# A change to a kernel

A Trainium2 kernel in raw Bass. Each change is traced through the code before it is run; then its result is given, and at the end why.

## The inputs

From the reference program:

~~~python
D_MODEL = 1024
BATCH = 1
SEQ = 512
DEPTH = 2
GRID_W = 64
CTX_LEN = 256
HEAD_DIM = 128
A_Q_HEADS = 4
A_KV_HEADS = 2
B_Q_HEADS = 4
B_KV_HEADS = 2
A_GROUP = A_Q_HEADS // A_KV_HEADS
B_GROUP = B_Q_HEADS // B_KV_HEADS
A_QW = A_Q_HEADS * HEAD_DIM
A_KVW = A_KV_HEADS * HEAD_DIM
B_QW = B_Q_HEADS * HEAD_DIM
B_KVW = B_KV_HEADS * HEAD_DIM
ATTN_SECTIONS = (A_QW, A_KVW, A_KVW, B_QW, B_KVW, B_KVW)
ATTN_IN = A_QW + 2 * A_KVW + B_QW + 2 * B_KVW
ATTN_MIX = A_QW + B_QW
ATTN_SCALE = HEAD_DIM ** -0.5
Q_BLOCK = 128
WINDOW = 128
ROPE_THETA = 10000.0
ROPE_AXIS_DIM = HEAD_DIM // 2
GLA_HEADS = 4
GLA_KEY_DIM = D_MODEL // 2
GLA_VAL_DIM = D_MODEL
GLA_DK = GLA_KEY_DIM // GLA_HEADS
GLA_DV = GLA_VAL_DIM // GLA_HEADS
GLA_IN = 2 * GLA_KEY_DIM + 2 * GLA_VAL_DIM
GLA_GATE_RANK = 16
GLA_GATE_NORM = 16.0
GLA_CHUNK = 64
D_FF = 2816
CONV_W = 3
N_ATTN_LAYERS = (DEPTH + 1) // 2
N_GLA_LAYERS = DEPTH // 2
DEEPNORM_ALPHA = (2 * DEPTH) ** 0.25
EPS = 1e-6
def setup_inputs(seed: int = 0) -> dict:
    key = jax.random.key(seed)
    ks = jax.random.split(key, 23)
    def nrm(k, shape, scale):
        return jax.random.normal(k, shape, jnp.float32) * scale
    d, f = D_MODEL, D_FF
    na, ng = N_ATTN_LAYERS, N_GLA_LAYERS
    return {
        'x': nrm(ks[0], (BATCH, SEQ, d), 1.0),
        'c': nrm(ks[1], (BATCH, d), 1.0),
        'ctx': nrm(ks[2], (BATCH, CTX_LEN, d), 1.0),
        'c_ctx': nrm(ks[3], (d,), 1.0),
        'ada_w': nrm(ks[4], (DEPTH, d, 6 * d), 0.5 * d ** -0.5),
        'ada_b': nrm(ks[5], (DEPTH, 6 * d), 0.01),
        'ln_g': 1.0 + nrm(ks[6], (DEPTH, 2, d), 0.02),
        'ln_b': nrm(ks[7], (DEPTH, 2, d), 0.02),
        'ffn_w_up': nrm(ks[8], (DEPTH, d, 2 * f), d ** -0.5),
        'ffn_conv_w': nrm(ks[9], (DEPTH, CONV_W, 2 * f), CONV_W ** -0.5),
        'ffn_conv_b': nrm(ks[10], (DEPTH, 2 * f), 0.01),
        'ffn_w_down': nrm(ks[11], (DEPTH, f, d), DEEPNORM_BETA * f ** -0.5),
        'attn_w_in': nrm(ks[12], (na, d, ATTN_IN), d ** -0.5),
        'attn_q_norm': 1.0 + nrm(ks[13], (na, HEAD_DIM), 0.02),
        'attn_k_norm': 1.0 + nrm(ks[14], (na, HEAD_DIM), 0.02),
        'attn_sink': nrm(ks[15], (na, B_Q_HEADS), 0.5),
        'attn_w_out': nrm(ks[16], (na, ATTN_MIX, d), DEEPNORM_BETA * ATTN_MIX ** -0.5),
        'gla_w_in': nrm(ks[17], (ng, d, GLA_IN), d ** -0.5),
        'gla_w_a1': nrm(ks[18], (ng, 2, d, GLA_GATE_RANK), d ** -0.5),
        'gla_w_a2': nrm(ks[19], (ng, 2, GLA_GATE_RANK, GLA_KEY_DIM), GLA_GATE_RANK ** -0.5),
        'gla_b_a': 1.0 + nrm(ks[20], (ng, 2, GLA_KEY_DIM), 0.5),
        'gla_head_norm': 1.0 + nrm(ks[21], (ng, GLA_DV), 0.02),
        'gla_w_out': nrm(ks[22], (ng, GLA_VAL_DIM, d), DEEPNORM_BETA * GLA_VAL_DIM ** -0.5),
    }
def setup_inputs(seed=0):
    import zlib
    import numpy as np
    out = dict(_drawn_inputs(seed))
    spreads = {}
    factors = {'ctx': 4.134,
     'c_ctx': 3.07,
     'ada_b': 8.0,
     'ffn_conv_b': 25.443,
     'attn_q_norm': 8.0,
     'attn_k_norm': 8.0,
     'attn_sink': 64.0,
     'gla_w_a1': 3.751,
     'gla_w_a2': 3.864,
     'gla_b_a': 3.005,
     'gla_head_norm': 46.752}
    for name, (base, spread) in spreads.items():
        noise = np.random.default_rng([zlib.crc32(name.encode()), seed]).standard_normal(out[name].shape)
        drawn = base * np.exp(spread * noise) if base else spread * noise
        out[name] = jnp.asarray(drawn.astype(out[name].dtype))
    for name, factor in factors.items():
        out[name] = (out[name] * factor).astype(out[name].dtype)
    return out
~~~

## The kernel

This version passes the check below. Parts that the changes do not touch are left out, as marked.

~~~python
from contextlib import ExitStack, nullcontext
import concourse.bass as bass
from concourse import mybir
FP32 = mybir.dt.float32
FP32R = mybir.dt.float32r
ALU = mybir.AluOpType
ACT = mybir.ActivationFunctionType
AX = mybir.AxisListType
P = 128
D_MODEL = 1024
KT = D_MODEL // P
LAT = 512
CTX = 256
TOK = LAT + CTX
GRID_W = 64
HEAD_DIM = 128
# ... lines 17 to 20 left out
FT = D_FF // P
FF_GROUPS = (8, 8, 6)
CONV_W = 3
# ... lines 24 to 32 left out
ATTN_COLS = [0, 1, 2, 3, 4, 5, 8, 9, 10, 11, 12, 13, 6, 7, 14, 15]
# ... lines 34 to 45 left out
ADA_TILES = 48
SH1, SC1, G1, SH2, SC2, G2 = range(0, ADA_TILES, KT)
FIRST_PAIRS = [(first + 2 * m) // 2 for m in range(KT // 2) for first in (SH1, SC1)]
# ... lines 49 to 51 left out
VEC = {}
# ... lines 53 to 57 left out
class Order:
    def __init__(self, engine, sem):
        self.engine, self.sem, self.n, self.extra = engine, sem, 0, 0
    def mark(self, instruction):
        instruction.then_inc(self.sem, 1)
        self.n += 1
        return self.n + self.extra
    def wait(self, value=None):
        self.engine.wait_ge(self.sem, self.n + self.extra if value is None else value)
# ... lines 67 to 71 left out
def trunk(nc, x_in, vec_in, rep_in, slabs_in, first_in, ada_in, rope_in, band_in, eye_in, a2_in, level_in, out):
    ctx = ExitStack()
    with ctx:
# ... lines 75 to 83 left out
        h_res = place("h_res", [KT, TOK])
        x_at = top[0]
        x_hi = place("x_hi", [KT, TOK], FP32R)
        x_lo = place("x_lo", [KT, TOK], FP32R)
# ... lines 88 to 95 left out
        ada_w = [place(f"ada_w{j}", [2, KT * P]) for j in range(2)]
# ... lines 97 to 99 left out
        mods = place("mods", [2, ADA_TILES, 2])
        cond = place("cond", [KT, 2])
        cond_rep_at = top[0]
        cond_rep = place("cond_rep", [2, KT * P])
        mean_w = place("mean_w", [1])
        ones = place("ones", [1])
        ada_raw = place("ada_raw", [2, 2, 2])
# ... lines 107 to 113 left out
        def scratch(at, *shapes, dtype=FP32):
            got = []
# ... lines 116 to 149 left out
        both_b = nc.alloc_sbuf_tensor_at("both_b", [P, 2, LAT], FP32, offset=raw_at + 3 * 4 * KT * P)
        k_tok = nc.alloc_sbuf_tensor_at("k_tok", [P, 5, P], FP32, offset=raw_at)
        [level_f], _ = scratch(gla_at, ("level_f", [2 * GLA_LEVELS, P]))
        [chunk_sum, decay], _ = scratch(sums_at, ("chunk_sum", [2, GLA_HEADS, 6]), ("decay", [2, GLA_HEADS, 6]))
        [o_hi2, o_lo2], at = scratch(x_at, ("o_hi2", [KT, LAT]), ("o_lo2", [KT, LAT]), dtype=FP32R)
# ... lines 155 to 161 stand in the diff
                 "probs_done", "turned", "turn_copied", "pv_done", "pv_copied", "o_hi", "residual", "summed",
                 "stat_done", "h_ready", "mod_f", "x_hi_done", "centred", "std_done", "lin_done", "silu_done",
                 "acc_free", "hid_split", "a2_in", "level_in", "level_done", "low_done", "logit_done",
                 "abs_done", "log_done", "ld_done", "diff_done", "fade_done", "both_done", "gram_done",
                 "level_used", "q_diff", "q_exp", "q_done", "k_diff", "k_exp", "k_done", "k_turned",
# ... lines 167 to 170 left out
        sem = {n: ctx.enter_context(nc.semaphore(n)) for n in names}
        raw_in = [ctx.enter_context(nc.semaphore(f"raw_in{j}")) for j in range(4)]
        ada_in_sem = [ctx.enter_context(nc.semaphore(f"ada_in{j}")) for j in range(2)]
        x_loaded = [ctx.enter_context(nc.semaphore(f"x_loaded{j}")) for j in range(KT // 2)]
# ... lines 175 to 180 left out
        def tile_of(n, tokens):
            return h_res[:, bass.ds(n, 1), 0:tokens].rearrange("p a b -> p (a b)")
        def square(h):
            return square_a[:, h % 3, :]
        def col(name, k=0, n=1):
            return vec[:, bass.ds(VEC[name] + k, n)]
        HALVES = ((0, LAT), (LAT, TOK))
        LEVELS = 1 + 2 * GLA_LEVELS
        SCAN = ((4, 5, 0, 1, 2), (5, 4, 3, 2, 1))
# ... lines 190 to 197 stand in the diff
            return pm[3][:, a:b]
        def state_sum(j):
            return (pm[1][:, 256 * j:256 * (j + 1)] if j < 4 else pm[3][:, 0:256])
        def both(m):
            return both_a[:, 0, :] if m % 3 == 2 else both_b[:, m % 3, :]
        def level_bank(n):
            return pm[0][:, 512 * (n % 2):512 * (n % 2) + LAT]
        def segments(b, z, h, src=None):
            m = 1 << b
            v = (cum[:, z, h, 0:LAT] if src is None else src).rearrange("p (n t) -> p n t", t=2 * m)
            mid = m - 1 if z == 0 else m
            return v[:, :, 0:m], v[:, :, m:2 * m], v[:, :, mid:mid + 1].to_broadcast([P, LAT // (2 * m), m])
        def chunks(v):
            return v.rearrange("p (n t) -> p n t", t=GLA_CHUNK)
# ... lines 212 to 218 stand in the diff
                sp.dma_start(raw[slot][:, :], slabs_in[s]).then_inc(raw_in[slot], 16)
            def ada_load(n, slot, taken=None):
                sp.wait_ge(sem["ada_taken"], n - 1 if taken is None else taken)
                sp.dma_start(ada_w[slot][:, :, :].rearrange("p a b -> p (a b)"), ada_in[n]).then_inc(ada_in_sem[slot], 16)
            for m in range(KT // 2):
                for j in (2 * m + 1, 2 * m):
                    sp.dma_start(ada_w[j][:, :, :].rearrange("p a b -> p (a b)"), (first_in[m] if j % 2 == 0 else ada_in[FIRST_PAIRS[j]])).then_inc(
# ... lines 226 to 232 stand in the diff
            for n in range(2):
                ada_load(8 + n, n)
            with sp.Fori(2, 4) as i:
                for u in range(4):
                    slab_load(4 * i + u, u)
                    if u % 2 == 0:
                        ada_load(2 * i + 6 + u // 2, u // 2)
            for u in range(4):
                slab_load(16 + u, u)
            sp.dma_start(eye[:, :], eye_in).then_inc(sem["const_in"], 16)
            sp.dma_start(band[:, :], band_in).then_inc(sem["const_in"], 16)
            for n in range(14, 16):
                ada_load(n, n % 2)
            for u in range(2):
                slab_load(20 + u, u)
# ... lines 248 to 263 left out
            sp.wait_ge(sem["ada_taken"], ADA_TILES)
            sp.dma_start(a2[0:2 * GLA_RANK, :, :], a2_in).then_inc(sem["a2_in"], 16)
# ... lines 266 to 268 left out
            sp.wait_ge(sem["v_copied"], TOK // P + 8)
            sp.dma_start(level_f[:, :, :], level_in).then_inc(sem["level_in"], 16)
            for u in range(3):
                slab_load(4 * 29 + u, u)
            sp.wait_ge(sem["gram_done"], LEVELS * GLA_HEADS)
            slab_load(4 * 29 + 3, 3)
            sp.wait_ge(sem["s_prod"], 2 * GLA_HEADS)
# ... lines 276 to 279 left out
            for n in range(KT):
                sp.wait_ge(sem["h_ready"], 3 * KT + n + 1)
                sp.dma_start(out[:, n, :], h_res[:, n, 0:LAT]).then_inc(sem["out_done"], 16)
            sp.wait_ge(sem["out_done"], 16 * KT)
        @block.tensor
        def _(pe):
            def slab(base, i, u, hi, lo, tokens, tiles=KT, ready=None, value=0):
                s = base + u + i * 4
                slot, out_p = (base + u) % 2, pm[(base + u) % 2]
                pe.wait_ge(sem["split_lo"], s + 1)
                if not (isinstance(s, int) and s < 2):
                    pe.wait_ge(sem["psum_free"], s - 1)
# ... lines 292 to 300 left out
                last.then_inc(sem["slab_done"], 1)
            def first_slabs(base, hi, lo, tokens, tiles, before=None):
                for n, (k, ready, value) in enumerate(tiles):
                    if before is not None:
                        before(n)
                    if n == 0:
                        pe.wait_ge(sem["split_lo"], base + 2)
                        if base > 0:
                            pe.wait_ge(sem["psum_free"], base)
                    pe.wait_ge(ready, value)
                    ks = slice(k * P, (k + 1) * P)
                    for slot in (base % 2, (base + 1) % 2):
# ... lines 313 to 317 left out
                        if n == KT - 1:
                            last.then_inc(sem["slab_done"], 1)
            def modulated(count):
                return [(k, sem["x_ready"], KT * count + k + 1) for k in range(KT)]
            def spread(dst, per_token):
                return pe.matmul(dst, per_token.to_broadcast([P, P]), eye[:, :], start=True, stop=True)
            def stats(c, tokens=TOK):
# ... lines 325 to 327 left out
                    for t in range(tokens // P):
                        last = pe.matmul(pm[2][:, 6 * j + t:6 * j + t + 1], part[:, t * P:(t + 1) * P], mean_w[:, 0:1],
                                         start=True, stop=True)
                last.then_inc(sem["stat_done"], 1)
                for j, ready, where in ((0, sem["mean_done"], spread_m), (2, sem["r_done"], spread_r)):
                    pe.wait_ge(ready, c + 1)
# ... lines 334 to 350 stand in the diff
                        if m < KT // 2:
                            first_shift(m)
            first_slabs(0, x_hi, x_lo, TOK, modulated(0), before=first_pairs)
            def head_squares(h):
                pe.wait_ge(sem["squared"], h + 1)
                for t in range(TOK // P):
                    last = pe.matmul(pm[3][:, 6 * h + t:6 * h + t + 1], square(h)[:, t * P:(t + 1) * P], ones[:, 0:1],
                                     start=True, stop=True)
                last.then_inc(sem["ssq_done"], 1)
            for s in range(2, 8):
                slab(0, 0, s, x_hi, x_lo, TOK)
                head_squares(s - 2)
            with pe.Fori(2, 4) as i:
                for u in range(4):
                    slab(0, i, u, x_hi, x_lo, TOK)
            pe.wait_ge(sem["const_in"], 48)
            pe.wait_ge(sem["psum_free"], N_ATTN_IN)
# ... lines 368 to 471 left out
                    pe.wait_ge(sem["psum_free"], s_v + u + 1 + 4 * i)
# ... lines 473 to 485 left out
            pe.wait_ge(sem["psum_free"], S_GLA_OUT)
# ... lines 487 to 578 left out
        def _(act):
            order = Order(act, sem["act_seq"])
            def split(s, slot):
                act.wait_ge(raw_in[slot % 4], 16 * (s // 4 + 1) if isinstance(s, int) else s)
                act.activation(w_hi[slot % 2][:, :], raw[slot % 4][:, :], ACT.Copy).then_inc(sem["split_hi"], 1)
            def step(base, i, u, evacuate, first=False):
                s = base + u + 4 * i
                act.wait_ge(sem["slab_done"], s + 1)
# ... lines 587 to 589 left out
                if not (isinstance(s, int) and s + 2 >= N_SLABS):
                    act.wait_ge(raw_in[nxt % 4], 16 * (nxt // 4 + 1) + 16 * i)
                    act.activation(w_hi[nxt % 2][:, :], raw[nxt % 4][:, :], ACT.Copy).then_inc(sem["split_hi"], 1)
                if not first:
                    evacuate(s, i, u, pm[(base + u) % 2])
# ... lines 595 to 602 stand in the diff
                    last = act.activation(mod_t[:, n % 4, a:b], h_res[:, n, a:b], ACT.Identity,
                                          bias=shift[:, n, c:c + 1], scale=scale[:, n, c:c + 1])
                last.then_inc(sem["mod_f"], 1)
            def high_part(n, first, tokens):
# ... lines 607 to 616 stand in the diff
                for u in range(4):
                    step(0, i, u, copy_qkv)
            act.wait_ge(sem["ssq_done"], 6)
            act.wait_ge(sem["roped"], 12)
            act.activation(head_r[:, :, :].rearrange("p a b -> p (a b)"), pm[3][:, 0:36], ACT.Sqrt, bias=col("eps"),
                           scale=1.0 / HEAD_DIM).then_inc(sem["std_done"], 1)
# ... lines 623 to 629 left out
            def out_hi(n):
                u = UNITS[n]
                act.wait_ge(sem["pv_done"], n + 1)
                act.activation(x_hi[:, u["out"], u["q0"]:u["q0"] + P], pm[n % 4][:, TOK:TOK + P], ACT.Copy).then_inc(
                    sem["o_hi"], 1)
            def exponentiate(n):
# ... lines 636 to 641 left out
                act.activation(probs[:, n % 2, 0:width], pm[n % 4][:, 0:width], ACT.Exp, bias=r[:, 1:2],
                               scale=unit_scale(u), accum_out=r[:, 2:3]).then_inc(sem["exp_done"], 1)
                if u["sink"] is not None:
                    act.activation(r[:, 3:4], col("sink", u["sink"]), ACT.Exp, bias=r[:, 1:2], scale=-1.0).then_inc(
# ... lines 646 to 655 left out
            def residual_phase(base, layer, part, tokens, norm=None):
                act.wait_ge(sem["ada_taken"], 12 if base == S_ATTN_OUT else 24 * (layer + 1))
                def evacuate(s, i, u, src):
# ... lines 659 to 663 left out
                    for c, (a, b) in enumerate(halves):
                        last = act.activation(tmp[:, u % 2, a:b], src[:, a:b], ACT.Copy,
                                              scale=mods[:, layer, bass.ds(part + n, 1), c])
                    last.then_inc(sem["psum_free"], 1)
# ... lines 668 to 681 left out
            def norm_phase(c, tokens):
                act.wait_ge(sem["var_done"], c + 1)
                n = tokens // P
                act.activation(small[:, 2, 0:n], small[:, 1, 0:n], ACT.Sqrt, bias=col("eps")).then_inc(sem["std2"], 1)
                if c == 3:
                    for n in range(KT):
                        act.wait_ge(sem["centred"], KT * c + n + 1)
                        act.activation(h_res[:, n, 0:tokens], h_res[:, n, 0:tokens], ACT.Identity, bias=col("ln_b", KT * c + n),
                                       scale=col("ln_g", KT * c + n)).then_inc(sem["h_ready"], 1)
# ... lines 691 to 699 left out
            def ffn(base, layer, tokens):
                s0 = base
                done = FT * layer
                for g, tiles in enumerate(FF_GROUPS):
                    with act.Fori(0, tiles // 2) as i:
                        for u in range(4):
                            def evacuate(s, i, u, src):
# ... lines 707 to 711 left out
                                act.activation(acc[:, 0:tokens], src[:, 0:tokens], ACT.Identity,
                                               bias=vec[:, bass.ds(VEC["conv_b"] + 2 * FT * layer + tile, 1)],
                                               scale=vec[:, bass.ds(VEC["conv_w"] + 2 * FT * (CONV_W * layer + 1) + tile, 1)]
                                               ).then_inc(sem["lin_done"], 1)
                                if u % 2 == 1:
                                    act.wait_ge(sem["psum_free"], s)
                                    act.activation(acc_g[:, 0:tokens], acc_g[:, 0:tokens], ACT.Silu).then_inc(
# ... lines 719 to 729 left out
            def take_low(s, i, u, src):
                act.activation(low[0:2 * GLA_RANK, :], src[0:2 * GLA_RANK, 0:TOK], ACT.Copy).then_inc(sem["psum_free"], 1)
                act.wait_ge(sem["psum_free"], s + 1)
                act.sem_inc(sem["low_done"], 1)
            def take_key(s, i, u, src):
                act.activation(gla_k[:, u - 1, :], src[:, 0:TOK], ACT.Copy).then_inc(sem["psum_free"], 1)
# ... lines 736 to 757 left out
                    act.activation(v_turn[:, u % 2, :], src[:, 0:TOK], ACT.Copy).then_inc(sem["psum_free"], 1)
# ... lines 759 to 768 left out
            def take_query(s, i, u, src):
                act.activation(gla_q[:, u, :], src[:, 0:LAT], ACT.Copy, scale=P ** -0.5).then_inc(sem["psum_free"], 1)
            def take_gate(s, i, u, src):
                act.activation(gla_g[:, bass.ds(4 * i + u, 1), :], src[:, 0:LAT].rearrange("p (a b) -> p a b", a=1),
                               ACT.Silu).then_inc(sem["psum_free"], 1)
# ... lines 774 to 779 left out
            act.activation(decay[:, :, :, :].rearrange("p a b c -> p (a b c)"),
                           chunk_sum[:, :, :, :].rearrange("p a b c -> p (a b c)"), ACT.Exp, scale=INV).then_inc(
                sem["decay_done"], 1)
            act.wait_ge(sem["slab_done"], S_GLA_OUT)
            def key_decay(q):
                h = q // 2
                if q % 2 == 0:
                    act.wait_ge(sem["k_diff"], h + 1)
                    src = k_out[:, :]
                else:
                    act.wait_ge(sem["k_turned"], q)
                    src = cum[:, 1, h, :]
                act.activation(k_out[:, :], src, ACT.Exp, scale=INV).then_inc(sem["k_exp"], 1)
            def copy_keys(q):
                act.wait_ge(sem["k_turned"], q + 1)
                if q == 0:
                    act.wait_ge(sem["split_lo"], S_GLA_OUT)
# ... lines 797 to 800 left out
            def query_decay(h):
                act.wait_ge(sem["q_diff"], h + 1)
                act.activation(q_in[0][:, :], cum[:, 0, h, 0:LAT], ACT.Exp, scale=INV)
                act.activation(q_in[1][:, :], q_in[1][:, :], ACT.Exp, scale=INV).then_inc(sem["q_exp"], 1)
            def diagonal(h):
# ... lines 806 to 811 left out
                act.activation(pairs[:, h % 2, :], level_bank(n), ACT.Copy, scale=2.0).then_inc(sem["level_used"], 1)
# ... lines 813 to 818 left out
            def output_std(h):
                act.wait_ge(sem["o_ssq"], h + 1)
                act.activation(small[:, 2, 0:4], pm[1][:, 512:516], ACT.Sqrt, bias=col("eps"), scale=1.0 / (2 * P)).then_inc(
# ... lines 822 to 832 left out
            for h in range(GLA_HEADS):
                for lv in range(LEVELS - 1):
                    m = (LEVELS - 1) * h + lv
                    act.wait_ge(sem["diff_done"], m + 1)
                    act.activation(fade[:, m % 4, :], fade[:, m % 4, :], ACT.Exp, scale=INV).then_inc(sem["fade_done"], 1)
# ... lines 838 to 865 left out
        def _(dve):
            order = Order(dve, sem["dve_seq"])
            def rest(s, nxt, i=0):
                dve.wait_ge(sem["split_hi"], s + 1)
                dve.tensor_tensor(w_lo[nxt % 2][:, :], raw[nxt % 4][:, :], w_hi[nxt % 2][:, :].bitcast(FP32),
                                  ALU.subtract).then_inc(sem["split_lo"], 1)
            def step(base, i, u, evacuate=None, first=False):
# ... lines 873 to 875 left out
                if not (isinstance(s, int) and s + 2 >= N_SLABS):
                    rest(s + 2, base + u + 2)
                if evacuate is not None and not first:
                    evacuate(s, i, u, pm[(base + u) % 2])
            dve.memset(mean_w[:, :], 1.0 / D_MODEL).then_inc(sem["ones_done"], 1)
            dve.memset(ones[:, :], 1.0).then_inc(sem["ones_done"], 1)
            dve.memset(acc_g[:, 0:1], 0.0).then_inc(sem["acc_free"], 1)
            def row_dots(weights, to, junk):
                for half in range(2):
                    w = weights[:, half, :]
                    if half == 1:
                        order.wait(junk_written)
                    junk_written = order.mark(dve.tensor_tensor_reduce(
                        junk[:, :], w, cond_rep[:, 0, :], 1.0, 0.0, ALU.mult, ALU.add, to[:, half, 0:1]))
# ... lines 890 to 899 stand in the diff
                row_dots(ada_w[buffer], ada_raw[:, buffer, :, :], junk)
                take_pair(2 * n, ada_raw[:, buffer, :, :])
# ... lines 902 to 931 stand in the diff
                dve.wait_ge(sem["psum_free"], h + 1)
                if h >= 2:
                    dve.wait_ge(sem["roped"], h - 1)
                if h < 6:
                    g = col("q_norm") if h < N_HEADS else col("k_norm")
                    dve.scalar_tensor_tensor(rope_s[0:64, b, :], z[64:128, :], g[64:128, :], rope[64:128, 1, :],
                                             ALU.mult, ALU.mult)
                    dve.scalar_tensor_tensor(rope_s[64:128, b, :], z[0:64, :], g[0:64, :], rope[0:64, 1, :],
                                             ALU.mult, ALU.mult)
                    dve.scalar_tensor_tensor(rope_c[:, b, :], z, g, rope[:, 0, :], ALU.mult, ALU.mult).then_inc(
                        sem["rope_p"], 1)
                    dve.wait_ge(sem["squared"], h + 1)
                    order.mark(dve.tensor_scalar(qkv[:, h, LAT:TOK], qkv[:, h, LAT:TOK], g, None, ALU.mult))
                else:
                    dve.tensor_tensor(rope_s[0:64, b, :], z[64:128, :], rope[64:128, 1, :], ALU.mult)
                    dve.tensor_tensor(rope_s[64:128, b, :], z[0:64, :], rope[0:64, 1, :], ALU.mult)
                    dve.tensor_tensor(rope_c[:, b, :], z, rope[:, 0, :], ALU.mult).then_inc(sem["rope_p"], 1)
                dve.wait_ge(sem["rope_p"], h + 1)
                dve.tensor_tensor(z, rope_c[:, b, :], rope_s[:, b, :], ALU.add).then_inc(sem["roped"], 1)
# ... lines 951 to 961 left out
            order.wait()
            dve.tensor_scalar(head_r[:, 0:N_HEADS, :], head_r[:, 0:N_HEADS, :], ATTN_SCALE, None, ALU.mult).then_inc(
                sem["rms_done"], 1)
            for h in range(N_KV):
# ... lines 966 to 969 left out
                dve.tensor_tensor(k, k, pm[2 + h][:, 0:TOK], ALU.mult).then_inc(sem["normed"], 1)
            def out_lo(n):
# ... lines 972 to 974 left out
                dve.tensor_tensor(x_lo[:, u["out"], dst], pm[n % 4][:, TOK:TOK + P], x_hi[:, u["out"], dst].bitcast(FP32),
                                  ALU.subtract).then_inc(sem["pv_copied"], 1)
# ... lines 977 to 981 left out
            def shift(n):
# ... lines 983 to 987 left out
                order.wait()
                if u["sink"] is None:
                    dve.tensor_scalar(r[:, 1:2], r[:, 0:1], unit_scale(u), -1.0, ALU.mult, ALU.mult).then_inc(
                        sem["shift_done"], 1)
                else:
                    dve.tensor_scalar(r[:, 1:2], r[:, 0:1], -ATTN_SCALE, col("sink", u["sink"]), ALU.mult, ALU.min).then_inc(
                        sem["shift_done"], 1)
            def normalise(n):
# ... lines 996 to 1000 left out
                if u["sink"] is not None:
                    dve.wait_ge(sem["exp_sink"], sum(x["sink"] is not None for x in UNITS[:n + 1]))
                    order.mark(dve.tensor_tensor(r[:, 5:6], r[:, 2:3], r[:, 3:4], ALU.add))
                    order.wait()
                    total = r[:, 5:6]
                order.mark(dve.reciprocal(r[:, 6:7], total))
                order.wait()
                dve.tensor_scalar(probs[:, n % 2, 0:width], probs[:, n % 2, 0:width], r[:, 6:7], None,
                                  ALU.mult).then_inc(sem["probs_done"], 1)
# ... lines 1010 to 1022 left out
            def residual_phase(base, tokens, scale, norm=None, beside=None, per=0):
                first = done[0]
                if norm is not None:
                    order.mark(dve.memset(sum1[:, 0:tokens], 0.0))
                    order.wait()
                def evacuate(s, i, u, src):
                    n = 4 * i + u
                    dve.wait_ge(sem["psum_free"], s + 1)
                    dve.scalar_tensor_tensor(tile_of(n, tokens), tile_of(n, tokens), scale,
                                             tmp[:, u % 2 if not isinstance(n, int) else n % 2, 0:tokens],
                                             ALU.mult, ALU.add).then_inc(sem["residual"], 1)
                    if norm is not None:
# ... lines 1035 to 1037 left out
                        dve.tensor_tensor(sum1[:, 0:tokens], sum1[:, 0:tokens], tile_of(n, tokens), ALU.add).then_inc(
# ... lines 1039 to 1057 left out
            def fuse(c):
                g, b = col("ln_g", KT * c, KT), col("ln_b", KT * c, KT)
                layer, scale, shift_ = ((0, SC2, SH2), (1, SC1, SH1), (1, SC2, SH2))[c]
                dve.wait_ge(sem["ada_taken"], (20, 48, 48)[c])
# ... lines 1062 to 1096 left out
                    dve.wait_ge(sem["mod_f"], KT * (c + 1) + n + 1)
# ... lines 1098 to 1135 left out
                                last.then_inc(sem["psum_free"], 1)
                                if u % 2 == 1:
                                    dve.wait_ge(sem["psum_free"], s + 1)
# ... lines 1139 to 1162 left out
            def decays(j):
# ... lines 1164 to 1168 left out
                order.wait()
                dve.wait_ge(sem["log_done"], j + 1)
                order.mark(dve.tensor_tensor(clipped[:, :], clipped[:, :], soft[:, j % 2, :], ALU.subtract))
                order.wait()
                order.mark(dve.tensor_tensor_scan(cum[:, z, h, :], restart[:, :], clipped[:, :], 0.0, ALU.mult, ALU.add))
                order.wait()
                last = dve.tensor_copy(chunk_sum[:, z, h, :].unsqueeze(2), chunks(cum[:, z, h, :])[:, :, P - 1:P])
                if z == 1:
                    order.mark(last)
                    order.wait()
# ... lines 1179 to 1191 left out
            dve.wait_ge(sem["psum_free"], S_GLA_OUT)
# ... lines 1193 to 1199 left out
            def level_diff(m):
# ... lines 1201 to 1208 left out
                dve.tensor_tensor(to_right, right, mid, ALU.subtract).then_inc(sem["diff_done"], 1)
            def key_diff(h):
                if h >= 1:
                    dve.wait_ge(sem["k_turned"], 2 * h)
                dve.tensor_tensor(chunks(k_out[:, :]), totals(0, h, 6), chunks(cum[:, 0, h, :]), ALU.subtract).then_inc(
                    sem["k_diff"], 1)
            def scan(q):
# ... lines 1216 to 1219 left out
                for j in range(5):
                    n = 5 * q + j
                    dst, src = state(z, STATE[z][j]), state_sum(j)
                    if j == 0:
                        dve.tensor_copy(dst, src).then_inc(sem["s_done"], 1)
                    else:
                        dve.wait_ge(sem["s_done"], n)
                        c = SCAN[z][j]
                        dve.scalar_tensor_tensor(dst, state(z, STATE[z][j - 1]), decay[:, z, h, c:c + 1], src,
                                                 ALU.mult, ALU.add).then_inc(sem["s_done"], 1)
            def query_diff(h):
                if h >= 1:
                    dve.wait_ge(sem["o_done"], h)
                dve.tensor_tensor(chunks(q_in[1][:, :]), totals(1, h, 4), chunks(cum[:, 1, h, 0:LAT]), ALU.subtract).then_inc(
# ... lines 1234 to 1237 left out
            def scale_output(h):
                dve.wait_ge(sem["o_r_copied"], h + 1)
                for vt in range(2):
                    dve.scalar_tensor_tensor(o_buf[:, vt, :], pm[3][:, 512 * vt:512 * (vt + 1)], col("head_norm", vt),
                                             o_r[:, :], ALU.mult, ALU.mult).then_inc(sem["o_scaled"], 1)
            def output_low(h):
                for vt in range(2):
                    dve.wait_ge(sem["o_hi_done"], 2 * h + vt + 1)
                    dve.tensor_tensor(o_lo2[:, 2 * h + vt, :], o_buf[:, vt, :], o_hi2[:, 2 * h + vt, :].bitcast(FP32),
                                      ALU.subtract).then_inc(sem["o_ready"], 1)
# ... lines 1248 to 1278 left out
            norm_phase(3, LAT)
        @block.gpsimd
        def _(pool):
            order = Order(pool, sem["pool_seq"])
            def low_part(first, tokens):
                for n in range(KT):
# ... lines 1285 to 1291 stand in the diff
                    if s >= 3:
                        pool.wait_ge(sem["ssq_done"], s - 2)
                    pool.tensor_tensor(square(s), qkv[:, s, :], qkv[:, s, :], ALU.mult).then_inc(sem["squared"], 1)
            def sums_phase(c, tokens):
                order.mark(pool.memset(sum2[:, 0:tokens], 0.0))
                order.wait()
                for n in range(KT):
# ... lines 1299 to 1301 left out
                    pool.tensor_tensor(sum2[:, 0:tokens], sum2[:, 0:tokens], sq_t[:, n % 2, 0:tokens],
                                       ALU.add).then_inc(sem["summed"], 1)
# ... lines 1304 to 1308 left out
            pool.wait_ge(sem["psum_free"], S_GLA_OUT)
            def fade_keys(q):
                pool.wait_ge(sem["k_exp"], q + 1)
                pool.tensor_tensor(k_out[:, :], k_out[:, :], gla_k[:, q // 2, :], ALU.mult).then_inc(sem["k_done"], 1)
# ... lines 1313 to 1317 left out
            def gate_output(h):
                for vt in range(2):
                    pool.wait_ge(sem["o_scaled"], 2 * h + vt + 1)
                    pool.tensor_tensor(o_buf[:, vt, :], o_buf[:, vt, :], gla_g[:, 2 * h + vt, :], ALU.mult).then_inc(
# ... lines 1322 to 1375 left out
def _slabs(attn_w_in, attn_w_out, gla_w_in, gla_w_a1, gla_w_out, ffn_w_up, ffn_w_down):
# ... lines 1377 to 1382 left out
    def ffn(layer):
        got, first = [], 0
# ... lines 1385 to 1390 left out
    got = [cut(attn_w_in[0], n) for n in ATTN_COLS] + [cut(attn_w_out[0], n) for n in range(KT)] + ffn(0)
# ... lines 1392 to 1397 left out
def kernel(x, c, ctx, c_ctx, ada_w, ada_b, ln_g, ln_b, ffn_w_up, ffn_conv_w, ffn_conv_b, ffn_w_down,
# ... lines 1399 to 1408 left out
    got = run_bass_kernel_spmd(nc, [arrays], core_ids=[0]).results[0]["out"]
    return np.ascontiguousarray(np.asarray(got).transpose(2, 1, 0).reshape(1, LAT, D_MODEL))
# ... lines 1411 to 1414 left out
def _arrays(np, x, c, ctx, c_ctx, ada_w, ada_b, ln_g, ln_b, ffn_w_up, ffn_conv_w, ffn_conv_b, ffn_w_down,
            attn_w_in, attn_q_norm, attn_k_norm, attn_sink, attn_w_out,
            gla_w_in, gla_w_a1, gla_w_a2, gla_b_a, gla_head_norm, gla_w_out):
    tokens = np.concatenate([x[0], ctx[0]], axis=0)
    cond = np.stack([_columns(c[0]), _columns(c_ctx)], axis=-1).reshape(P, 2 * KT)
    vec = np.concatenate([
        cond, _columns(ada_b), _columns(ln_g), _columns(ln_b), _columns(ffn_conv_w), _columns(ffn_conv_b),
        _columns(attn_q_norm), _columns(attn_k_norm), np.broadcast_to(attn_sink, (P, N_HEADS)),
        _columns(gla_b_a), _columns(gla_head_norm), np.full((P, 1), EPS, np.float32)], axis=1)
# ... lines 1424 to 1430 stand in the diff
    t = np.arange(LAT)
    freq = np.power(np.float32(ROPE_THETA), -np.arange(HEAD_DIM // 4, dtype=np.float32) * 2.0 / (HEAD_DIM // 2))
    freq = freq.astype(np.float32)
    angle = np.concatenate([(t // GRID_W).astype(np.float32)[:, None] * freq,
                            (t % GRID_W).astype(np.float32)[:, None] * freq], axis=-1).T
    rope = np.stack([np.concatenate([np.cos(angle)] * 2), np.concatenate([np.sin(angle), -np.sin(angle)])], axis=1)
    q, k = np.arange(P)[:, None], np.arange(3 * P)[None, :] - P
    band = np.where(np.abs(k - q) <= WINDOW, 0.0, MASKED)
    first, second = np.arange(P)[:, None], np.arange(P)[None, :]
# ... lines 1440 to 1450 left out
~~~

## The check

Each version is built for the chip and then run in the instruction-level simulator with its race detector on. The run must end, and the outputs must be finite and agree with the reference within bounds. A version can fail by a data race, a semaphore race, a deadlock, NaN or inf, wrong values, a read of memory that it has not written, or a refusal by the build. The simulator fills memory that was never written with NaN and refuses most reads of bytes that still belong to an earlier tile. The race detector takes semaphore waits and drains, with what follows from them, as order. Queue order serves between TensorE's matmuls and transposes, except in the row-tile case below; on another engine it does not order a compute instruction's write after an earlier compute instruction's read, whatever the distance. It also counts as data races, when nothing orders them, two engines on one PSUM bank and 32-partition quadrant, reads included; two matmuls from different row tiles of one tiling mode into one bank and quadrant; and two Pool instructions in which different Q7 cores both read or both write the same 16 partitions, the cores being counted from each operand's start partition. A wait on an engine's compute instruction covers its earlier compute instructions. Most reads of SBUF or PSUM bytes last written under another tensor's name are refused, padding included.

## Change 1, to the kernel above

~~~diff
--- before.py
+++ after.py
@@ -155,7 +155,7 @@
         [pairs, fade, both_a, o_r], _ = scratch(
             at, ("pairs", [2, LAT]), ("fade", [4, LAT]), ("both_a", [1, LAT]), ("o_r", [LAT]))
         pm = [ctx.enter_context(nc.psum_tensor(f"pm{j}", [P, 1024], FP32)) for j in range(4)]
-        names = ["split_hi", "split_lo", "slab_done", "psum_free", "ada_done", "ada_taken", "rep_in", "rep_done",
+        names = ["split_hi", "split_lo", "slab_done", "psum_free", "ada_done", "ada_taken", "rep_in", "rep_done", "rep_spread",
                  "vec_in", "const_in", "cond_done", "ones_done", "x_ready",
                  "hid_ready", "act_seq", "dve_seq", "pool_seq", "out_done", "ssq_done", "squared", "normed",
                  "roped", "rope_p", "v_turned", "v_copied", "score_done", "shift_done", "exp_done",
@@ -190,8 +190,8 @@
         STATE = ((3, 0, 1, 2, 3), (0, 3, 2, 1, 0))
         def state(z, c):
             return h_res[:, 4 * z + c, LAT:TOK]
-        def ada_bank(buffer):
-            return pm[2][:, 512 * (buffer % 2):512 * (buffer % 2) + 4]
+        def ada_bank(tile):
+            return pm[2 + tile % 4 // 2][:, 512 * (tile % 2):512 * (tile % 2) + 2]
         def spread_r(a, b):
             return pm[2][:, a:b]
         def spread_m(a, b):
@@ -212,7 +212,7 @@
         @block.sync
         def _(sp):
             sp.dma_start(vec[:, :], vec_in).then_inc(sem["vec_in"], 16)
-            sp.dma_start(cond_rep[:, :, :], rep_in).then_inc(sem["rep_in"], 16)
+            sp.dma_start(cond_rep[0:1, :, :], rep_in).then_inc(sem["rep_in"], 16)
             def slab_load(s, slot):
                 if not (isinstance(s, int) and s < 4):
                     sp.wait_ge(sem["split_lo"], s - 3)
@@ -226,7 +226,11 @@
                         ada_first[j], 16)
                     if j % 2 == 1:
                         sp.dma_start(h_res[:, 2 * m:2 * m + 2, :], x_in[:, 2 * m:2 * m + 2, :]).then_inc(x_loaded[m], 16)
-                slab_load(m, m)
+                if m == 0:
+                    slab_load(0, 0)
+                    slab_load(1, 1)
+            slab_load(2, 2)
+            slab_load(3, 3)
             sp.dma_start(rope[:, :, :], rope_in).then_inc(sem["const_in"], 16)
             for u in range(4):
                 slab_load(4 + u, u)
@@ -334,17 +338,24 @@
                     for t in range(tokens // P):
                         last = spread(where(t * P, (t + 1) * P), small[:, j, t:t + 1])
                     last.then_inc(sem["spread"], 1)
+            pe.wait_ge(sem["ones_done"], 2)
+            pe.wait_ge(sem["rep_in"], 16)
+            for c in range(2):
+                for a in (0, 512):
+                    last = pe.matmul(pm[c][:, a:a + 512], ones[0:1, 0:1].to_broadcast([1, P]), cond_rep[0:1, c, a:a + 512],
+                                     start=True, stop=True)
+                last.then_inc(sem["rep_spread"], 1)
             pe.wait_ge(sem["cond_done"], 1)
             def first_shift(m):
                 pe.wait_ge(ada_first[2 * m], 16)
-                if m >= 2:
-                    pe.wait_ge(sem["ada_taken"], 2 * m - 3)
                 for half in range(2):
+                    if m >= 2:
+                        pe.wait_ge(sem["ada_taken"], 2 * m + half - 3)
                     for k in range(KT):
-                        last = pe.matmul(ada_bank(m)[:, 2 * half:2 * half + 2],
+                        last = pe.matmul(ada_bank(2 * m + half),
                                          ada_w[2 * m][:, half, k * P:(k + 1) * P],
                                          cond[:, k, :], start=(k == 0), stop=(k == KT - 1))
-                last.then_inc(sem["ada_done"], 1)
+                    last.then_inc(sem["ada_done"], 1)
             def first_pairs(k):
                 if k % 2 == 0:
                     for m in ((0, 1) if k == 0 else (k // 2 + 1,)):
@@ -595,8 +606,11 @@
             act.wait_ge(sem["vec_in"], 16)
             act.activation(cond[:, :, :].rearrange("p a b -> p (a b)"), col("cond", 0, 2 * KT), ACT.Silu).then_inc(
                 sem["cond_done"], 1)
-            act.wait_ge(sem["rep_in"], 16)
-            act.activation(cond_rep[:, :, :], cond_rep[:, :, :], ACT.Silu).then_inc(sem["rep_done"], 1)
+            for c in range(2):
+                act.wait_ge(sem["rep_spread"], c + 1)
+                act.activation(cond_rep[:, c, :], pm[c][:, :], ACT.Silu).then_inc(sem["rep_done"], 1)
+            for s in range(2):
+                split(s, s)
             def modulate(n, first, tokens, scale, shift):
                 act.wait_ge(sem["x_ready"], first + n - 3)
                 for c, (a, b) in enumerate(HALVES if tokens == TOK else HALVES[:1]):
@@ -607,10 +621,15 @@
                 act.wait_ge(sem["mod_f"], first + n + 1)
                 act.activation(x_hi[:, n, 0:tokens], mod_t[:, n % 4, 0:tokens], ACT.Copy).then_inc(sem["x_hi_done"], 1)
             for n in range(KT):
+                act.wait_ge(sem["ada_taken"], n + 1)
+                act.wait_ge(x_loaded[n // 2], 16)
+                if n >= 4:
+                    act.wait_ge(sem["x_ready"], n - 3)
+                for c, (a, b) in enumerate(HALVES):
+                    last = act.activation(mod_t[:, n % 4, a:b], h_res[:, n, a:b], ACT.Identity,
+                                          bias=mods[:, 0, SH1 + n, c:c + 1], scale=mods[:, 0, SC1 + n, c:c + 1])
+                last.then_inc(sem["mod_f"], 1)
                 high_part(n, 0, TOK)
-                if n == 1:
-                    for s in range(2):
-                        split(s, s)
             def copy_qkv(s, i, u, src):
                 act.activation(qkv[:, s, :], src[:, 0:TOK], ACT.Copy).then_inc(sem["psum_free"], 1)
             with act.Fori(0, 4) as i:
@@ -890,10 +909,10 @@
                     last = dve.tensor_tensor_reduce(w, w, cond_rep[:, 1, :], 1.0, 0.0, ALU.mult, ALU.add, to[:, half, 1:2])
                 order.mark(last)
                 order.wait()
-            def take_pair(tile, src, scale=False):
+            def take_pair(tile, src):
                 got = mods[:, :, :, :].rearrange("p l n c -> p (l n) c")[:, bass.ds(tile, 2), :]
                 bias = col("ada_b", tile, 2).unsqueeze(2).to_broadcast([P, 2, 2])
-                dve.scalar_tensor_tensor(got, src, 1.0 if scale else 0.0, bias, ALU.add, ALU.add).then_inc(
+                dve.tensor_tensor(got, src, bias, ALU.add).then_inc(
                     sem["ada_taken"], 1)
             def ada_pair(n, buffer, count, junk):
                 dve.wait_ge(ada_in_sem[buffer], 16 * count)
@@ -902,30 +921,40 @@
             dve.wait_ge(sem["vec_in"], 16)
             dve.tensor_scalar(col("sink", 0, N_HEADS), col("sink", 0, N_HEADS), -1.0, None, ALU.mult).then_inc(
                 sem["sink_done"], 1)
-            dve.wait_ge(sem["cond_done"], 1)
-            dve.wait_ge(sem["rep_done"], 1)
-            for n in range(KT):
-                m = n // 2
-                if n % 2 == 0:
+            dve.wait_ge(sem["rep_done"], 2)
+            def first_scale(m, half):
+                w, to = ada_w[2 * m + 1][:, half, :], ada_raw[:, m % 2, half, :]
+                if half == 0:
                     dve.wait_ge(ada_first[2 * m + 1], 16)
-                    row_dots(ada_w[2 * m + 1], ada_raw[:, m % 2, :, :], junk_a)
-                    if m == 1:
-                        for s in range(2):
-                            rest(s, s)
-                    dve.wait_ge(sem["ada_done"], m + 1)
-                    take_pair(2 * FIRST_PAIRS[n], ada_bank(m).rearrange("p (a b) -> p a b", b=2))
-                else:
-                    take_pair(2 * FIRST_PAIRS[n], ada_raw[:, m % 2, :, :], scale=True)
-                if n % 2 == 1:
-                    dve.wait_ge(sem["ada_taken"], n + 1)
-                    dve.wait_ge(x_loaded[n // 2], 16)
-                    for m in (n - 1, n):
-                        if m >= 4:
-                            dve.wait_ge(sem["x_ready"], m - 3)
-                        for c, (a, b) in enumerate(HALVES):
-                            last = dve.tensor_scalar(mod_t[:, m % 4, a:b], h_res[:, m, a:b], mods[:, 0, SC1 + m, c:c + 1],
-                                                     mods[:, 0, SH1 + m, c:c + 1], ALU.mult, ALU.add)
-                        last.then_inc(sem["mod_f"], 1)
+                if m > 0 or half == 1:
+                    order.wait()
+                order.mark(dve.tensor_tensor_reduce(junk_a[:, :], w, cond_rep[:, 0, :], 1.0, 0.0, ALU.mult, ALU.add,
+                                                    to[:, 0:1]))
+                order.mark(dve.tensor_tensor_reduce(w, w, cond_rep[:, 1, :], 1.0, 0.0, ALU.mult, ALU.add, to[:, 1:2]))
+            def take_first(n):
+                m, half = n // 2, n % 2
+                order.wait()
+                dve.wait_ge(sem["ada_done"], n + 1)
+                dve.tensor_scalar(mods[:, 0, SH1 + n, :], ada_bank(n), col("ada_b", SH1 + n),
+                                  None, ALU.add)
+                dve.tensor_scalar(mods[:, 0, SC1 + n, :], ada_raw[:, m % 2, half, :], col("ada_b", SC1 + n), 1.0,
+                                  ALU.add, ALU.add).then_inc(sem["ada_taken"], 1)
+            def first_low(n):
+                dve.wait_ge(sem["x_hi_done"], n + 1)
+                dve.tensor_tensor(x_lo[:, n, :], mod_t[:, n % 4, :], x_hi[:, n, :].bitcast(FP32),
+                                  ALU.subtract).then_inc(sem["x_ready"], 1)
+            for m in range(KT // 2):
+                for half in range(2):
+                    first_scale(m, half)
+                    if m > 0:
+                        first_low(2 * m - 2 + half)
+                if m == 0:
+                    for s in range(2):
+                        rest(s, s)
+                for half in range(2):
+                    take_first(2 * m + half)
+            for half in range(2):
+                first_low(KT - 2 + half)
             def rotate(h):
                 z = qkv[:, h, 0:LAT]
                 b = h % 2
@@ -1285,7 +1314,6 @@
                     pool.wait_ge(sem["x_hi_done"], first + n + 1)
                     pool.tensor_tensor(x_lo[:, n, 0:tokens], mod_t[:, n % 4, 0:tokens], x_hi[:, n, 0:tokens].bitcast(FP32),
                                        ALU.subtract).then_inc(sem["x_ready"], 1)
-            low_part(0, TOK)
             for s in range(N_ATTN_IN):
                 if s < 6:
                     pool.wait_ge(sem["psum_free"], s + 1)
@@ -1424,7 +1452,7 @@
     ada = ada_w.reshape(2, D_MODEL, ADA_TILES // 2, 2, P).transpose(0, 2, 4, 3, 1).reshape(ADA_TILES, P, 2 * KT * P)
     first_ada = ada_w[0].reshape(KT, P, ADA_TILES // 2, 2, P).transpose(2, 1, 3, 0, 4).reshape(
         ADA_TILES // 2, P, 2 * KT * P)[0:KT // 2]
-    cond_rep = np.broadcast_to(np.stack([c[0], c_ctx]), (P, 2, D_MODEL))
+    cond_rep = np.stack([c[0], c_ctx]).reshape(1, 2, D_MODEL)
     a2 = np.zeros((2 * GLA_RANK, 2, GLA_HEADS * P), np.float32)
     for z in range(2):
         a2[z * GLA_RANK:(z + 1) * GLA_RANK, z] = gla_w_a2[0, z]
~~~

### Trace

**Step 1. The diff in order.**
- `names` gains `rep_spread`.
- `ada_bank(tile)` picks one of four banks (pm[2], pm[3]) and returns 2 columns.
- The `rep_in` DMA fills only `cond_rep[0:1]`.
- Slabs 0 and 1 load after m=0; slabs 2 and 3 load after the loop.
- PE broadcasts cond_rep through pm[0] and pm[1]. `first_shift` waits and increments per half.
- ACT applies Silu from pm[c] into cond_rep, splits slabs 0 and 1 early, and now makes mod_t.
- DVE: `take_pair` loses `scale`; the first loop becomes `first_scale`, `take_first` and `first_low`.
- Pool loses `low_part(0, TOK)`.
- Host: cond_rep becomes [1, 2, 1024].

**Step 2. Broadcast operands.** `ones[0:1, 0:1].to_broadcast([1, P])` is stationary with K=1, M=128. `cond_rep[0:1, c, a:a + 512]` is moving: 512 fp32, 2 KiB out, exactly one bank. The PSUM page of the Trainium skill limits a matmul output to one bank, and offsets 0 and 512 each begin one. `ones` is ready by `ones_done` 2 (two memsets, one increment each), and the row by `rep_in` 16. All four matmuls start at partition 0, so there is one row tile. The result is 1.0 × value on every partition.

**Step 3. ACT rewrites cond_rep while PE may read it?** For c=0 ACT waits `rep_spread` 1, set by the second c=0 matmul, which covers the first. It then writes `cond_rep[:, 0, :]` while PE may read `[0:1, 1, :]`: different bytes. ACT reads banks of pm[0] while PE writes pm[1]: different banks. For c=1 the wait is 2. The DMA write is ordered through PE's `rep_in` wait. All 128 partitions are written under the name cond_rep before DVE reads them, because DVE waits `rep_done` 2 and each activation adds one.

**Step 4. Reuse of pm[0] and pm[1] by the first slabs.** PE waits `split_lo` 2 at n=0. DVE issues `rest(0)` and `rest(1)` after its `rep_done` 2 wait, so both ACT reads precede the slab matmuls.

**Step 5. ada_bank.** Tiles 0 to 3 go to pm2 bank 0, pm2 bank 1, pm3 bank 0, pm3 bank 1; tiles 4 to 7 repeat. Tile 4 waits `ada_taken` 1, tile 5 waits 2, tile 6 waits 3, tile 7 waits 4. `take_first(n)` increments `ada_taken` on its second instruction, which covers the first one's bank read. DVE reads bank n after `ada_done` n+1. While DVE reads tile 0, PE can be only in the banks of tiles 1 to 3. Each accumulation group has its bank to itself, so `start` clears no open group. `head_squares` enters pm[3] only after all of `x_ready`, hence after `take_first(7)`.

**Step 6. Does the chain of waits close?**
- PE at k=0 issues tiles 0 to 3.
- DVE m=0: scales, rests (need `split_hi` 1 and 2; ACT splits straight after Silu, and SP loads slabs 0 and 1 without waits), `take_first(0)`, `take_first(1)`.
- ACT n=0, 1 then run. DVE m=1: `first_low(0)` and `(1)` need `x_hi_done` 1 and 2: met. `take_first(2)`, `(3)` need `ada_done` 3 and 4: met.
- PE passes k=0, 1 on `x_ready` 1 and 2, issues tiles 4 and 5 before k=2. DVE m=2: `first_low(2)`, `(3)`, then `ada_done` 5 and 6: met.
- PE at k=4 issues tiles 6 and 7 after `x_ready` 4. DVE m=3: `first_low(4)`, `(5)`, then `ada_done` 7 and 8: met. Tiles 6 and 7 finish last.

There is no cycle.

**Step 7. mod_t slots.** At n=4 ACT overwrites slot 0 after `x_ready` 1, from `first_low(0)`, which itself waited `x_hi_done` 1. Both old readers are therefore finished. At n=7 the wait is 4. `high_part` waits `mod_f` n+1, and the two half-activations carry one increment on the last. mods are read after `ada_taken` n+1, h_res after `x_loaded[n // 2]`.

**Step 8. DVE hazards on junk_a, ada_raw and w.** Before every reduce pair except the first, `order.wait()` covers the earlier marks, so junk_a is safe. `take_first` waits on all marks before reading ada_raw. At m=2, `ada_raw[:, 0, half, 0:1]` is rewritten after reads in `take_first(0)` and `(1)`. Does anything order that? `first_low(0)` and `(1)` in m=1 waited `x_hi_done` 2, and ACT got there through `ada_taken` 2: ordered. For m=3 `first_low(3)` does the same, and for the later `ada_pair`, `x_hi_done` 8.

Within a pair the first reduce reads `w` and the second writes it in place, with no wait between them. By the stated rule this looks like a write after an unordered read. The very same two instructions stand back to back in printed `row_dots`, on the same kind of buffer, with no wait between, in a version that the detector accepted. The pair itself is not new, and the half or buffer differs between pairs. It remains the least comfortable spot, though the accepted run is direct evidence on this exact sequence.

**Step 9. Values.** Pair m of `first_in` holds tiles SH1+2m and +1, so tile 2m+half = n fits `mods[:, 0, SH1 + n, :]`. `ada_in[FIRST_PAIRS[2m+1]]` holds SC1+2m+half. The scale gets + ada_b + 1.0, as `take_pair(scale=True)` gave. Other pairs get src + bias, as 0.0 did. ACT Identity computes scale·in + bias, matching mult then add. Pointer-plus-immediate scalars are legal on VectorE, and one PSUM input is within the PSUM page's limit of one tensor.

**Step 10. Counters and removed waits.** `ada_taken` still ends the first phase at 8, so `ada_load(8, 0)` (7) and `ada_load(9, 1)` (8) hold; `ada_taken` 7 implies tile 0's and 1's reads are long done. `x_ready`, `mod_f` and `x_hi_done` still total 8. `ada_done` totals 8 instead of 4; its printed waits all follow. DVE's dropped `cond_done` wait guarded `cond`, which DVE does not touch; PE still waits for it. DVE's dropped `x_loaded` waits follow through ACT and `x_hi_done`, so later h_res writes are ordered. Pool's first square waits `psum_free` 1, which follows all eight `first_low`.

**Step 11. Early split.** w_hi and w_lo are now written while ada_w[2] and [3] are live. Where ada_w[2..7] lie is left out. In the old code ACT's `split` came at n=1, when ada_w[4] to [7] were pending too, and nothing printed shows an overlap. Slabs and ada loads coexisted before, so raw is separate. The shape of `rep_in` in the build is left out as well.

**Step 12. Forecast.** No printed line yields a fault. The riskiest new access is ACT's in-place refill of cond_rep beside PE's row reads and the reuse of pm[0] and pm[1]. `rep_spread` c+1 closes the first, and `rep_done` 2 followed by `split_lo` 2 closes the second. Residual risk lies in the unseen placement and in the in-place `w` pair. A pass is expected.

Verdict before the run: it passes the check (chance of passing: 84 in 100).

### Result

The version passed the check. It also gave the right result on a Trainium2 chip.

## Why change 1 passed

A near version failed with a data race:

~~~text
PsumBankConflict: PSUM bank conflict (core 0): DVE READ(pm2) and the earlier PE WRITE(pm2) both use PSUM bank 4, partitions 0-31, and nothing orders them: the earlier instruction is PE instruction #20 and engine DVE is only synchronized with PE instructions through #12.
Prior Instruction I-546 :  PE Matmult out=[dt.float32@pm2_set+2:[[1024, 128], [1, 2]]] in=[dt.float32@cond_72_set+14:[[16, 128], [1, 2]], dt.float32@ada_w0_62_set+1920:[[2048, 128], [1, 128]]] start_tensor_calc=False stop_tensor_calc=True tile_size=(128, 128) tile_position=(0, 0)  update:S[ada_done]++1
[cut]
~~~

From that version to this one:

~~~diff
--- before.py
+++ after.py
@@ -191,6 +191,6 @@
         def state(z, c):
             return h_res[:, 4 * z + c, LAT:TOK]
-        def ada_bank(buffer):
-            return pm[2][:, 512 * (buffer % 2):512 * (buffer % 2) + 4]
+        def ada_bank(tile):
+            return pm[2 + tile % 4 // 2][:, 512 * (tile % 2):512 * (tile % 2) + 2]
         def spread_r(a, b):
             return pm[2][:, a:b]
@@ -349,9 +349,9 @@
             def first_shift(m):
                 pe.wait_ge(ada_first[2 * m], 16)
-                if m >= 2:
-                    pe.wait_ge(sem["ada_taken"], 2 * m - 2)
                 for half in range(2):
+                    if m >= 2:
+                        pe.wait_ge(sem["ada_taken"], 2 * m + half - 3)
                     for k in range(KT):
-                        last = pe.matmul(ada_bank(m)[:, 2 * half:2 * half + 2],
+                        last = pe.matmul(ada_bank(2 * m + half),
                                          ada_w[2 * m][:, half, k * P:(k + 1) * P],
                                          cond[:, k, :], start=(k == 0), stop=(k == KT - 1))
@@ -936,5 +936,5 @@
                 order.wait()
                 dve.wait_ge(sem["ada_done"], n + 1)
-                dve.tensor_scalar(mods[:, 0, SH1 + n, :], ada_bank(m)[:, 2 * half:2 * half + 2], col("ada_b", SH1 + n),
+                dve.tensor_scalar(mods[:, 0, SH1 + n, :], ada_bank(n), col("ada_b", SH1 + n),
                                   None, ALU.add)
                 dve.tensor_scalar(mods[:, 0, SC1 + n, :], ada_raw[:, m % 2, half, :], col("ada_b", SC1 + n), 1.0,
~~~

The easiest place to break is the shift-tile PSUM bank. PE now signals `ada_done` after each half, so `take_first(n)` can read while PE computes the next half. The PSUM page decides it: two engines on one bank and 32-partition quadrant collide, whatever the columns.

The near version kept `ada_bank(m)[:, 2 * half:2 * half + 2]`, one bank for both halves. Its message shows that collision. PE instruction #20 writes `pm2_set+2` from `ada_w0` at +1920, which is half 1, k=7: four broadcast matmuls plus sixteen. DVE was synchronized only through #12, the end of half 0 (4 + 8). So `take_first(0)` read bank 4 with half 1 unordered.

Here `ada_bank(tile)` gives tiles 0 to 3 a bank each in pm[2] and pm[3]. Reuse is held by `pe.wait_ge(sem["ada_taken"], 2 * m + half - 3)`: tiles 4 to 7 wait for 1 to 4, exactly the read of the tile four earlier. In the kernel before the change both halves also shared a bank, but `ada_done` rose once per pair, after the second half, so DVE never read a bank in which a half was still open.

The trace in hindsight. The forecast was right. Step 5 decided it: four banks, waits of 1 to 4, and `ada_taken` on the second instruction of `take_first`. Its closing step named cond_rep and pm[0] and pm[1] as riskiest, while the near version's run points to the bank of step 5. Step 11 rested on left-out lines, the placement of `ada_w` and the shape of `rep_in`; the pass settles both for the check. The doubt in step 8, the in-place reduce on `w` right after a reduce that reads it, was closed by the same pair in `row_dots`, and the pass agrees.

When a completion signal is split into finer steps and another engine reads one step's PSUM output while PE computes the next, check that each step's output has its own bank (or 32-partition quadrant) and that reuse waits for the read of the tile last there; disjoint columns of one bank do not separate two engines.
